# A change to a kernel

A Trainium2 kernel in raw Bass. Each change is traced through the code before it is run; then its result is given, and at the end why.

## The inputs

From the reference program:

~~~python
D_MODEL = 2048
BATCH = 1
SEQ = 256
DEPTH = 1
GRID_W = 64
CTX_LEN = 256
EPS = 1e-6
F32 = jnp.float32
SSD_D_INNER = 2048
SSD_HEADDIM = 64
SSD_HEADS = SSD_D_INNER // SSD_HEADDIM
SSD_GROUPS = 4
SSD_STATE = 128
SSD_CHUNK = 128
SSD_CONV = 5
SSD_GN = SSD_GROUPS * SSD_STATE
SSD_XBC = SSD_D_INNER + 2 * SSD_GN
HY_WIDTH = 2048
HY_ORDER = 2
HY_SHORT = 3
HY_EMB = 33
HY_BANDS = (HY_EMB - 1) // 2
HY_FILTER_HIDDEN = 64
HY_DECAY_TARGET = 1e-2
HY_FAST_DECAY_PCT = 0.3
HY_SLOW_DECAY_PCT = 1.5
N_BRANCH = 2
COL_Z = 0
COL_XBC = COL_Z + SSD_D_INNER
COL_DT = COL_XBC + SSD_XBC
COL_HY = COL_DT + 2 * SSD_HEADS
COL_GATE = COL_HY + (HY_ORDER + 1) * HY_WIDTH
IN_COLS = COL_GATE + N_BRANCH * D_MODEL
MOE_GROUPS = 4
MOE_PER_GROUP = 4
MOE_EXPERTS = MOE_GROUPS * MOE_PER_GROUP
MOE_HIDDEN = 512
MOE_TOPK = 2
kernel_name = 'hybrid_ssd_hyena_hmoe_dit_block'
~~~

The reference program's inputs, by name, type and shape:

~~~text
x: float32 [1, 256, 2048]
c: float32 [1, 2048]
ctx: float32 [1, 256, 2048]
c_ctx: float32 [2048]
ada_w: float32 [1, 2048, 12288]
ada_b: float32 [1, 12288]
norm1_g: float32 [1, 2048]
w_in: float32 [1, 2048, 15424]
ssd_conv_w: float32 [1, 5, 3072]
ssd_conv_b: float32 [1, 3072]
ssd_dt_bias: float32 [1, 2, 32]
ssd_a_log: float32 [1, 2, 32]
ssd_d: float32 [1, 32]
ssd_norm_g: float32 [1, 2048]
w_ssd_out: float32 [1, 2048, 2048]
hy_conv_w: float32 [1, 3, 6144]
hy_conv_b: float32 [1, 6144]
hy_f_w1: float32 [1, 33, 64]
hy_f_b1: float32 [1, 64]
hy_f_freq1: float32 [1, 64]
hy_f_w2: float32 [1, 64, 64]
hy_f_b2: float32 [1, 64]
hy_f_freq2: float32 [1, 64]
hy_f_w3: float32 [1, 64, 8192]
hy_bias: float32 [1, 2, 2048]
w_hy_out: float32 [1, 2048, 2048]
gate_b: float32 [1, 4096]
w_o: float32 [1, 2048, 2048]
norm2_g: float32 [1, 2048]
moe_w_rg: float32 [1, 2048, 4]
moe_b_rg: float32 [1, 4]
moe_w_re: float32 [1, 2048, 16]
moe_b_re: float32 [1, 16]
moe_w_gate: float32 [1, 16, 2048, 512]
moe_w_up: float32 [1, 16, 2048, 512]
moe_w_down: float32 [1, 16, 512, 2048]
final_g: float32 [2048]
~~~

## The kernel

This version passes the check below. Parts that the changes do not touch are left out, as marked.

~~~python
import math
from contextlib import ExitStack
import numpy as np
import concourse.bass as bass
from concourse import mybir
F32 = mybir.dt.float32
F32R = mybir.dt.float32r
ACT = mybir.ActivationFunctionType
ALU = mybir.AluOpType
AX_X = mybir.AxisListType.X
ds = bass.ds
P = 128
D = 2048
L = 256
KT = D // P
# ... lines 16 to 19 left out
HEADS, HDIM, GROUPS, STATE, CONV = 32, 64, 4, 128, 5
GH = HEADS // GROUPS
GC = GH * HDIM
XBC = D + 2 * GROUPS * STATE
XB = D + GROUPS * STATE
COL_XBC = D
COL_DT = COL_XBC + XBC
COL_HY = COL_DT + 2 * HEADS
HY_SHORT = 3
COL_GATE = COL_HY + 3 * D
FILT, EMB = 64, 33
# ... lines 31 to 33 left out
RAW, HL = 8, 4
# ... lines 35 to 42 left out
VEC_AT, _n = {}, 0
for _name, _rows in VEC_ROWS:
    VEC_AT[_name] = _n
    _n += _rows
VEC_N = _n
# ... lines 48 to 68 left out
    at = L / 2 - 0.5 - n
# ... lines 70 to 81 left out
class Steps:
    def __init__(self, sem):
        self.sem, self.base, self.i, self.per, self.local = sem, 0, None, 0, 0
# ... lines 85 to 88 left out
    def at(self, back=0):
        n = self.base + self.local - back
        return n if self.i is None else self.i * self.per + n
    def own(self, eng, ins):
        eng.wait_ge(self.sem, self.inc(ins))
    def enter(self, i, per, start=0):
        self.base, self.local, self.i, self.per = self.base + self.local - start * per, 0, i, per
# ... lines 96 to 102 left out
class Stream:
    def __init__(self, k, sem):
        self.k, self.done = k, 0
        self.full = [sem(f"raw_full{s}") for s in range(RAW)]
        self.w_used, self.hi_ready, self.lo_ready = sem("w_used"), sem("hi_ready"), sem("lo_ready")
        self.base = 0
    def slot(self, j, a):
        return self.k.raw[:, j % RAW, :].rearrange("p (a n) -> p a n", a=a)
    def hi(self, j, a):
        return self.k.w_hi[:, j % HL, :].rearrange("p (a n) -> p a n", a=a)
    def lo(self, j, a):
        return self.k.w_lo[:, j % HL, :].rearrange("p (a n) -> p a n", a=a)
    def load(self, sp, j, src):
# ... lines 116 to 122 stand in the diff
                if last and j + RAW >= per and following is None:
                    continue
                sp.wait_ge(used, i * per + (j + 1 + base))
                if j + RAW < per:
                    self.load(sp, j, src(i, j + RAW))
                elif last:
                    self.load(sp, j, following(j + RAW - per))
# ... lines 130 to 136 stand in the diff
        self.wait_full(act, i, per, j)
        act.wait_ge(self.w_used, i * per + (j + 1 + self.base))
        act.activation(self.k.w_hi[:, j % HL, :], self.k.raw[:, j % RAW, :], ACT.Copy).then_inc(self.hi_ready, 1)
    def split_lo(self, dve, i, per, j):
        dve.wait_ge(self.hi_ready, i * per + (j + 1 + self.base))
        dve.tensor_tensor(self.k.w_lo[:, j % HL, :], self.k.raw[:, j % RAW, :],
                          self.k.w_hi[:, j % HL, :].bitcast(F32), ALU.subtract).then_inc(self.lo_ready, 1)
def mm3(pe, out, lhs, rhs, start, stop):
    pe.matmul(out, lhs[0], rhs[0], start=start, stop=False)
    pe.matmul(out, lhs[0], rhs[1], start=False, stop=False)
    return pe.matmul(out, lhs[1], rhs[0], start=False, stop=stop)
def build(nc, io, consts):
    ctx = ExitStack()
    with ctx:
# ... lines 151 to 153 left out
        def place(name, shape, dt=F32, at=None):
            size = -(-4 * int(np.prod(shape[1:])) // 32) * 32
            where = addr[0] if at is None else at
            t = nc.alloc_sbuf_tensor_at(name, list(shape), dt, offset=where)
            assert where + size <= end, (name, where + size - end)
            if at is None:
                addr[0] += size
            k.where[name] = (where, where + size)
            return t
        def after(name):
            return k.where[name][1]
        def sem(name):
            return ctx.enter_context(nc.semaphore(name))
        def sems(phase, *names):
            return [sem(f"{phase}_{n}") for n in names]
        k.where = {}
        k.pool_turn = sem("pool_turn")
        k.own = Steps(sem("dve_own"))
        k.psum = [ctx.enter_context(nc.psum_tensor(f"bank{b}", [P, 512], F32)) for b in range(8)]
        k.raw = place("raw", [P, RAW, SUB])
        k.w_hi = place("w_hi", [P, HL, SUB], F32R)
        k.w_lo = place("w_lo", [P, HL, SUB], F32R)
        h_both = place("h", [P, 2, 2, KT, L], F32R)
        k.h_hi, k.h_lo = h_both[:, 0], h_both[:, 1]
# ... lines 178 to 181 left out
        k.ident, k.upper, k.lower, k.below, k.above, k.ones = (k.tri[:, n, :] for n in range(6))
        k.vcol = place("vcol", [P, VEC_SLOTS * P])
        k.modc = place("modc", [P, 2, KT, 2])
        k.cpad = place("cpad", [P, KT, 32])
        k.small = place("small", [P, 64])
        k.hmid = place("hmid", [P, L])
        free = addr[0]
        st = Stream(k, sem)
# ... lines 190 to 192 left out
        ada_w = wview(io["ada_w"][0])
        w_in = wview(io["w_in"][0])
        def ada_src(i, j):
            return ada_w[:, j // 2:j // 2 + 1, ds(i * D + (j % 2) * SUB, SUB)]
        def ada_strips(pe, bank, j, w):
            kt = j // 2
            for n in range(2):
                strip = 2 * (j % 2) + n
                mm = pe.matmul(bank[32 * strip:32 * strip + 32, :], k.cpad[:, kt, :], w[:, 0, n * 512:(n + 1) * 512],
                               start=(kt == 0), stop=(kt == KT - 1))
            return mm
# ... lines 204 to 209 left out
        def xbc_src(i, j):
            return col_src(w_in, COL_XBC, 512, i, j)
        def z_src(i, j):
            return row_src(w_in, 0, GC, i, j)
# ... lines 214 to 233 stand in the diff
                sp.dma_start(k.tri[:], consts["tri"]).then_inc(s.in_c, 16)
                for name, n in VEC_ROWS:
                    a = io[name][0] if io[name].ndim > 1 else io[name]
                    flat = a if a.ndim == 1 else (
                        a.rearrange("a n -> (a n)"))
                    src = flat[0:n * P].rearrange("(r m) -> r m", m=P)
                    r = 0
                    while r < n:
                        g = VEC_AT[name] + r
                        m = min(n - r, P - g % P)
                        sp.dma_start(rows[g % P:g % P + m, g // P, :], src[r:r + m, :]
# ... lines 245 to 253 stand in the diff
                pool.dma_start(toks[:, 0:TT, :], io["x"][0].rearrange("(t p) d -> p t d", p=P)).then_inc(s.in_tok, 16)
                pool.dma_start(toks[:, TT:2 * TT, :],
                               io["ctx"][0].rearrange("(t p) d -> p t d", p=P)).then_inc(s.in_tok, 16)
                pool.dma_start(feats[:], consts["feats"]).then_inc(s.in_small, 16)
                pool.dma_start(fw1[:], io["hy_f_w1"][0]).then_inc(s.in_small, 16)
                for half in range(2):
                    rows_ = slice(half * FILT, (half + 1) * FILT)
                    pool.dma_start(fw2[rows_, :], io["hy_f_w2"][0]).then_inc(s.in_small, 16)
# ... lines 262 to 319 stand in the diff
                act.wait_ge(s.in_tok, 32)
                for t in range(4):
                    if t:
                        act.wait_ge(own.sem, own.at())
                    own.inc(act.activation(junk[:], toks[:, t, :], ACT.Square,
# ... lines 325 to 355 stand in the diff
                    own.own(dve, dve.tensor_scalar(farg[:, 1, :], farg[:, 1, :], -ROT, None, ALU.add))
                    own.own(dve, dve.scalar_tensor_tensor(out=farg[:, 0, :], in0=farg[:, 1, :], scalar=-6.28125,
                                                          in1=farg[:, 0, :], op0=ALU.mult, op1=ALU.add))
                    own.own(dve, dve.scalar_tensor_tensor(out=farg[:, 0, :], in0=farg[:, 1, :],
                                                          scalar=-(2 * math.pi - 6.28125),
                                                          in1=farg[:, 0, :], op0=ALU.mult, op1=ALU.add))
                    own.own(dve, dve.tensor_scalar(farg[:, 0, :], farg[:, 0, :], math.pi, -math.pi, ALU.min, ALU.max))
                    dve.sem_inc(s.h1arg, 1)
                dve.wait_ge(s.act, 4)
                dve.tensor_scalar(k.small[:, 4:8], k.small[:, 0:4], 1.0 / D, EPS, ALU.mult,
                                  ALU.add).then_inc(s.norm, 1)
                dve.wait_ge(s.norm, 2)
                own.own(dve, dve.reciprocal(k.small[:, 12:16], k.small[:, 8:12]))
                for t in range(4):
                    ins = dve.tensor_scalar(toks[:, t, :], toks[:, t, :], k.small[:, 12 + t:13 + t], None, ALU.mult)
                    own.own(dve, ins)
# ... lines 372 to 418 stand in the diff
        adr = place("p3_ad", [P, 4, 64], at=after("p3_dt"))
        bc = place("p3_bc", [P, 5, HEADS], at=after("p3_ad"))
        assert after("p2_acc") <= k.where["p3_dt"][0]
        halves = place("p2_halves", [P, 64], at=after("p3_bc"))
# ... lines 423 to 460 stand in the diff
                    for t in range(4):
                        mm = pe.matmul(k.psum[7][:, t * 64:(t + 1) * 64], dtx[:, t * P:(t + 1) * P], halves[:],
                                       start=True, stop=True)
                    mm.then_inc(s.dt_tok, 1)
                def decay_sums():
                    pe.wait_ge(s.dts, 1)
# ... lines 467 to 483 left out
                    whole = k.psum[7][:, 256:320].rearrange("p (d h) -> p d h", d=2)
                    for d, (first, second) in enumerate(((3, 2), (2, 3))):
# ... lines 486 to 492 stand in the diff
                        j = 4 * p + q
                        pe.wait_ge(st.lo_ready, i * 8 + j + 1 + st.base)
                        for c in range(2):
                            for kk in range(4):
                                kt = 4 * q + kk
                                w = (st.hi(j, 4)[:, kk, c * P:(c + 1) * P], st.lo(j, 4)[:, kk, c * P:(c + 1) * P])
                                h = ((k.h_hi[:, :, kt, :], k.h_lo[:, :, kt, :]) if both else
# ... lines 500 to 506 stand in the diff
                    pe.wait_ge(s.tok_copied, i * 4 + 2 * p + 2)
                    for c in range(2):
                        for t in range(4):
# ... lines 510 to 525 stand in the diff
            def _(act):
                act.sem_inc(s.padded, 4)
                act.sem_inc(s.silud, 2)
                act.wait_ge(s.zeroed, 1)
                def copy_out(i, p, both):
                    act.wait_ge(st.w_used, i * 8 + 4 * p + 4 + HL + st.base)
                    act.wait_ge(s.conved, i * 4 + 2 * p + 2)
                    for c in range(2):
# ... lines 534 to 539 left out
                        ins.then_inc(s.padded, 1)
                def silu(i, p, both):
                    act.wait_ge(s.conved, i * 4 + 2 * p + 4)
                    if both:
                        act.wait_ge(s.turned, i * 4 + 2 * p + 2)
                    for c in range(2):
                        dst = k.xbc_act[:, 2 * p + c, :] if both else k.ct[:, 2 * p + c, :]
                        x = acc[:, c, 0:XPAD].rearrange("p (r n) -> p r n", r=ROWS)[:, :, 0:GRID_W]
                        ins = act.activation(dst[:, 0:L].rearrange("p (r n) -> p r n", r=ROWS), x, ACT.Silu)
# ... lines 549 to 557 stand in the diff
                    act.wait_ge(s.soft, 1)
                    act.activation(u4[:, 1, :], dtr[:].rearrange("p t n -> p (t n)"), ACT.Abs).then_inc(s.act, 1)
                    act.wait_ge(s.act, 2)
                    act.activation(u4[:, 1, :], u4[:, 1, :], ACT.Exp, scale=-1.0).then_inc(s.act, 1)
                    act.wait_ge(s.soft, 2)
                    act.activation(u4[:, 2, :], u4[:, 3, :], ACT.Ln).then_inc(s.act, 1)
                def decay_exps():
                    act.wait_ge(s.rest, 1)
# ... lines 566 to 595 stand in the diff
                copy_out(5, 1, False)
                silu(5, 1, False)
            @block.vector
            def _(dve):
                own = k.own
                dve.sem_inc(s.conved, 2)
                dve.sem_inc(s.tok_copied, 4)
                def conv(i, p, both):
                    dve.wait_ge(s.padded, i * 4 + 2 * p + 6)
                    dve.wait_ge(s.silud, i * 4 + 2 * p + 2)
# ... lines 606 to 612 left out
                    for tap in range(1, CONV):
                        for c in range(2):
                            dve.wait_ge(own.sem, own.at(1))
# ... lines 616 to 620 left out
                    dve.wait_ge(own.sem, own.at())
                    dve.sem_inc(s.conved, 2)
                def tokens(i, p):
                    for c in range(2):
                        dve.wait_ge(s.turned, i * 4 + 2 * p + c + 5)
# ... lines 626 to 637 stand in the diff
                    dve.wait_ge(s.bc, 48)
                    dt3 = dtr[:]
# ... lines 640 to 643 left out
                    dve.sem_inc(s.soft, 1)
                    dve.wait_ge(s.act, 3)
                    own.own(dve, dve.tensor_scalar(u4[:, 3, :], u4[:, 1, :], 1.0, None, ALU.add))
                    dve.sem_inc(s.soft, 1)
# ... lines 648 to 661 left out
                    dve.sem_inc(s.dts, 1)
                def decay_rest():
                    dve.wait_ge(s.sums, 1)
                    own.own(dve, dve.tensor_copy(u4[:, 0, 0:64], k.psum[7][:, 256:320]))
                    own.own(dve, dve.scalar_tensor_tensor(
                        out=ex[:, 4:6, :], in0=k.psum[6][:, 256:384].rearrange("p (t n) -> p t n", t=2), scalar=-1.0,
                        in1=u4[:, 0, 0:64].unsqueeze(1).to_broadcast([P, 2, 64]), op0=ALU.mult, op1=ALU.add))
# ... lines 669 to 696 stand in the diff
                conv(5, 1, False)
        st.done += 48
        st.base += 48
        ch, cl = k.where["h_hi"][0] + 4 * KT * L, k.where["h_lo"][0] + 4 * KT * L
# ... lines 701 to 725 left out
        ada_b = io["ada_b"][0:1, 2 * D:]
        ada_rows = nc.dram_tensor("ada_rows", (1, 4 * D), F32, kind="Internal").ap()
        k.ada_rows = ada_rows[0]
        with nc.Block() as block:
# ... lines 730 to 750 left out
            def _(pe):
                with pe.Fori(0, GROUPS) as g:
                    def ada(part):
                        if part == 0:
                            pe.wait_ge(s.ada_row, g + 1)
                        for j in range(4 * part, 4 * part + 4):
                            st.wait_full(pe, g, 32, j)
                            ada_strips(pe, k.psum[0], j, st.slot(j, 1)).then_inc(s.ada_used, 1)
# ... lines 759 to 779 left out
                    def between(z):
# ... lines 781 to 811 left out
            def _(act):
                act.sem_inc(s.ada_row, 1)
                with act.Fori(0, GROUPS) as g:
# ... lines 815 to 818 left out
                    def spans_b(z):
                        if z >= 2:
                            act.wait_ge(s.between, g * 4 + z - 1)
                        for h in range(4):
                            col = 4 * (z % 2) + h + HEADS
                            ins = act.activation(spans[z % 2][:, 1, h, :], k.above, ACT.Copy,
                                                 scale=adr[:, z // 2, ds(g * GH + col, 1)])
# ... lines 826 to 936 left out
        (z.gate, z.yz, z.sq, z.ms, z.root, z.scaled, z.turned, z.full, z.hi, z.lo, z.sig, z.kept, z.kept0) = sems(
            "p4", "gate", "yz", "sq", "ms", "root", "scaled", "turned", "full", "hi", "lo", "sig", "kept", "kept0")
        def gate_out_src(half, w_out):
            def src(i, j):
# ... lines 941 to 993 left out
        with nc.Block() as block:
# ... lines 995 to 998 left out
            def _(pool):
                pool.wait_ge(z.lo, GROUPS)
                pool.memset(pad[:], 0.0).then_inc(s.zeroed, 1)
                def load_filter(n):
# ... lines 1003 to 1005 left out
                    cols = slice((n // 2) * 512, (n // 2) * 512 + 512)
# ... lines 1007 to 1047 left out
            def _(pe):
# ... lines 1049 to 1061 left out
                def z_turn(i):
# ... lines 1063 to 1065 left out
                    for c in range(4):
                        for t in range(TT):
                            tr = pe.transpose(k.psum[2 + c // 2][:, (c % 2) * L + t * P:(c % 2) * L + (t + 1) * P],
                                              gz[:, t, c * P:(c + 1) * P], k.ident)
                    tr.then_inc(z.turned, 1)
                def quarter(n, q, banks, a):
                    pe.wait_ge(st.lo_ready, n + 1 + st.base)
                    for c in range(2):
                        for kk in range(4):
                            kt = 4 * q + kk
                            cols = slice(c * P, (c + 1) * P)
# ... lines 1077 to 1104 left out
                def project(b):
# ... lines 1106 to 1154 left out
                def turn(n):
                    pe.wait_ge(s.folded, n + 1)
                    if n % 2 == 0 and n:
                        pe.wait_ge(s.full, n // 2)
                    for part in range(2):
                        for c in range(4):
                            tr = pe.transpose(k.psum[4 + part][:, c * P:(c + 1) * P], fold[:, c, part, :], k.ident)
                    tr.then_inc(s.turned, 1)
# ... lines 1163 to 1454 left out
                def lows(i):
                    dve.wait_ge(s.hi, i + 1)
                    own.own(dve, dve.tensor_tensor(k.ys_lo[:, 4 * i:4 * i + 4, :], x2[:],
                                                   k.ys_hi[:, 4 * i:4 * i + 4, :].bitcast(F32), ALU.subtract))
# ... lines 1459 to 1509 left out
        LIGHT = MG - 1
# ... lines 1511 to 1518 left out
        pick = place("pick", [P, TT, LIGHT * P], at=gt1_at)
# ... lines 1520 to 1532 left out
        first = nc.alloc_sbuf_tensor_at("first", [P, MG], mybir.dt.int32, offset=after("halves8"))
# ... lines 1534 to 1543 left out
        most, rest, sel = k.small[:, 52:56], k.small[:, 56:60], k.small[:, 40:52].rearrange("p (q g) -> p q g", q=LIGHT)
# ... lines 1545 to 1548 left out
        (s.gated, s.merged, s.in_b, s.in_c, s.in_g, s.hi9, s.lo9, s.read, s.xd) = sems(
            "p7", "gated", "merged", "in_b", "in_c", "in_g", "hi9", "lo9", "read", "xd")
# ... lines 1551 to 1925 left out
                def silu(e):
                    act.wait_ge(st.w_used, gate_slab(e, 7) + 1 + HL + st.base)
                    if e:
                        act.wait_ge(s.hidt, e)
                    for t in range(tiles_of(e)):
                        ins = act.activation(sg[:, t, :], k.psum[t][:], ACT.Copy if little(e) else ACT.Silu)
                    ins.then_inc(s.silud, 1)
# ... lines 1933 to 2343 left out
def kernel(**inputs):
# ... lines 2345 to 2348 left out
    for name, value in inputs.items():
# ... lines 2350 to 2353 left out
        io[name] = nc.dram_tensor("in_" + name, a.shape, F32, kind="ExternalInput").ap()
# ... lines 2355 to 2357 left out
    io["out"] = nc.dram_tensor("out", (1, L, D), F32, kind="ExternalOutput").ap()
# ... lines 2359 to 2361 left out
~~~

## The check

Each version is built for the chip and then run in the instruction-level simulator with its race detector on. The run must end, and the outputs must be finite and agree with the reference within bounds. A version can fail by a data race, a semaphore race, a deadlock, NaN or inf, wrong values, a read of memory that it has not written, or a refusal by the build. The simulator fills memory that was never written with NaN and refuses most reads of bytes that still belong to an earlier tile.

## Change 1, to the kernel above

~~~diff
--- before.py
+++ after.py
@@ -116,7 +116,7 @@
         sp.dma_start(self.slot(j, src.shape[1]), src).then_inc(self.full[j % RAW], 16)
     def wait_full(self, eng, i, per, j):
         eng.wait_ge(self.full[j % RAW], i * (16 * per // RAW) + 16 * (self.done // RAW + j // RAW + 1))
-    def feed(self, sp, iters, per, src, used, following):
+    def feed(self, sp, iters, per, src, used, following, start=0):
         base = self.base if used is self.lo_ready else 0
         def one(i, last):
             for j in range(per):
@@ -130,7 +130,7 @@
                 else:
                     self.load(sp, j, src(i + 1, j + RAW - per))
         if iters > 1:
-            with sp.Fori(0, iters - 1) as i:
+            with sp.Fori(start, iters - 1) as i:
                 one(i, False)
         one(iters - 1, True)
     def split_hi(self, act, i, per, j):
@@ -214,20 +214,36 @@
         toks = place("p1_toks", [P, 4, D], at=free)
         mrow = place("p1_mrow", [P, 2, 512], at=after("p1_toks"))
         rows = place("p1_rows", [P, VEC_SLOTS, P], at=after("p1_mrow"))
-        junk = place("p1_junk", [P, D], at=k.where["h_lo"][0])
+        junk = place("p1_junk", [P, D], at=k.where["h_hi"][0])
         feats = place("p1_feats", [EMB, 2 * L], at=after("p1_rows"))
         fw1 = place("p1_fw1", [EMB, FILT], at=after("p1_feats"))
         fw2 = place("p1_fw2", [P, FILT], at=after("p1_fw1"))
         fvec = place("p1_fvec", [P, 4], at=after("p1_fw2"))
         farg = place("p1_farg", [P, 2, L], at=after("p1_fvec"))
         full = place("p1_full", [P, 4, 512], at=k.where["p1_toks"][0])
-        xt = place("p1_xt", [P, KT, 2 * L], at=k.where["w_hi"][0])
-        assert after("p1_xt") <= after("w_lo")
+        xt = place("p1_xt", [P, 2, KT, L], at=k.where["h_lo"][0])
+        k.xb = place("xb", [P, 4, XB], at=free)
+        k.ct = place("ct", [P, GROUPS, L], at=after("xb"))
+        k.xbc_act = place("xbc_act", [P, 4, 512], at=after("ct"))
+        wdt = place("wdt", [P, KT, 2 * HEADS], at=after("xbc_act"))
+        wdt_s = place("p1_wdt_s", [P, KT, P], F32R, at=after("wdt"))
+        assert after("p1_farg") <= k.where["wdt"][0]
+        strip_sum = k.small[:, 16:18]
         s = Box()
-        (s.in_rows, s.in_c, s.in_tok, s.in_small, s.colT, s.cols, s.cact, s.raw_used, s.mrow, s.mT, s.mod, s.act, s.h1mm, s.h1arg, s.hm, s.tokT, s.xt, s.fulls, s.hi, s.lo, s.norm) = sems(
+        (s.in_rows, s.in_c, s.in_tok, s.in_small, s.colT, s.cols, s.cact, s.raw_used, s.mrow, s.mT, s.mod, s.act, s.h1mm, s.h1arg, s.hm, s.tokT, s.xt, s.fulls, s.hi, s.lo, s.norm,
+         s.wdt, s.dt_hi, s.dt_lo) = sems(
             "p1", "in_rows", "in_c", "in_tok", "in_small", "colT", "cols", "cact", "raw_used", "mrow", "mT", "mod", "act",
-            "h1mm", "h1arg", "hm", "tokT", "xt", "fulls", "hi", "lo", "norm")
+            "h1mm", "h1arg", "hm", "tokT", "xt", "fulls", "hi", "lo", "norm", "wdt", "dt_hi", "dt_lo")
+        PER_GROUP, GROUPS1, AHEAD = 9, KT // 2, 3
+        k.steps_done = sem("p1_steps_done")
+        def first_src(n):
+            g, r = n // PER_GROUP, n % PER_GROUP
+            if r == 0:
+                return w_in[:, 2 * g:2 * g + 2, COL_XBC:COL_XBC + 512]
+            half, q = (r - 1) // 4, (r - 1) % 4
+            return ada_w[:, 4 * q:4 * q + 4, half * D + g * 256:half * D + (g + 1) * 256]
         ROT = 1.5 * 2.0 ** 23
+        st.done += 64
         with nc.Block() as block:
             @block.sync
             def _(sp):
@@ -245,9 +261,15 @@
                                      ).then_inc(s.in_c if name in ("c", "c_ctx") else s.in_rows, 16)
                         r += m
                     if name == "c_ctx":
-                        for j in range(RAW):
-                            st.load(sp, j, ada_src(0, j))
-                st.feed(sp, 2, 32, ada_src, s.raw_used, lambda j: xbc_src(0, j))
+                        for n in range(RAW):
+                            st.load(sp, n, first_src(n))
+                for n in range(RAW, PER_GROUP * GROUPS1 + RAW):
+                    g, r = (n - RAW) // PER_GROUP, (n - RAW) % PER_GROUP
+                    if r == 0:
+                        sp.wait_ge(st.lo_ready, g + 1)
+                    else:
+                        sp.wait_ge(s.raw_used, 8 * g + r)
+                    st.load(sp, n, first_src(n) if n < PER_GROUP * GROUPS1 else xbc_src(1, n - PER_GROUP * GROUPS1))
             n_rows_dma = sum((VEC_AT[n] + m - 1) // P - VEC_AT[n] // P + 1 for n, m in VEC_ROWS[2:])
             @block.gpsimd
             def _(pool):
@@ -262,58 +284,90 @@
                     for n, name in enumerate(["hy_f_b1", "hy_f_freq1", "hy_f_b2", "hy_f_freq2"]):
                         pool.dma_start(fvec[rows_, n:n + 1],
                                        io[name].rearrange("a m -> m a")).then_inc(s.in_small, 16)
+                pool.dma_start(wdt[:], w_in[:, :, COL_DT:COL_HY]).then_inc(s.wdt, 16)
             @block.tensor
             def _(pe):
+                pe.sem_inc(st.w_used, HL)
                 pe.wait_ge(s.in_c, 48)
                 pe.transpose(k.psum[4][:, 0:2 * KT], rows[0:2 * KT, 0, :], k.tri[0:2 * KT, 0, 0:2 * KT]).then_inc(s.colT, 1)
                 pe.wait_ge(s.cact, 1)
-                def ada(i, slabs):
-                    for j in slabs:
-                        st.wait_full(pe, i, 32, j)
-                        ada_strips(pe, k.psum[i], j, st.slot(j, 1)).then_inc(s.raw_used, 1)
-                def columns(i):
-                    pe.wait_ge(s.mrow, i + 1)
-                    out = k.psum[7][:, i * 32:(i + 1) * 32].rearrange("p (b v n) -> p b v n", b=4, v=2)
-                    pick = k.ident.rearrange("p (n m) -> p m n", m=32)[:, 0:2, :]
+                def ada(g):
+                    if g >= 2:
+                        pe.wait_ge(s.mrow, g - 1)
+                    bank = k.psum[4 + 2 * (g % 2)]
+                    for r in range(1, PER_GROUP):
+                        n = PER_GROUP * g + r
+                        half, q = (r - 1) // 4, (r - 1) % 4
+                        pe.wait_ge(st.full[n % RAW], 16 * (n // RAW + 1))
+                        for m in range(4):
+                            mm = pe.matmul(bank[32 * m:32 * m + 32, half * 256:(half + 1) * 256], k.cpad[:, 4 * q + m, :],
+                                           st.slot(n, 4)[:, m, :], start=(q == 0), stop=(q == 3))
+                        mm.then_inc(s.raw_used, 1)
+                def columns(g):
+                    pe.wait_ge(s.mrow, g + 1)
                     for b in range(4):
-                        mm = pe.matmul(out[:, b, :, :], mrow[:, i, b * P:(b + 1) * P], pick, start=True, stop=True)
+                        mm = pe.matmul(k.psum[7][:, g * 8 + 2 * b:g * 8 + 2 * b + 2], mrow[:, g % 2, b * P:(b + 1) * P],
+                                       strip_sum, start=True, stop=True)
                     mm.then_inc(s.mT, 1)
                 def tokens(kt):
-                    if kt == 0:
-                        pe.wait_ge(s.norm, 4)
-                    if kt >= 2:
-                        pe.wait_ge(s.xt, kt - 1)
+                    if kt >= 4:
+                        pe.wait_ge(s.xt, kt - 3)
                     for t in range(4):
-                        tr = pe.transpose(k.psum[2 + kt % 2][:, t * P:(t + 1) * P],
+                        tr = pe.transpose(k.psum[kt % 4][:, t * P:(t + 1) * P],
                                           toks[:, t, kt * P:(kt + 1) * P], k.ident)
                     tr.then_inc(s.tokT, 1)
-                ada(0, range(16))
+                def project(g):
+                    pe.wait_ge(st.lo_ready, g + 1)
+                    pe.wait_ge(s.lo, 2 * g + 2)
+                    for kk in range(2):
+                        kt = 2 * g + kk
+                        h = k.h_hi[:, :, kt, :], k.h_lo[:, :, kt, :]
+                        for c in range(4):
+                            cols = slice(c * P, (c + 1) * P)
+                            mm = mm3(pe, k.psum[c][:], (st.hi(g, 2)[:, kk, cols], st.lo(g, 2)[:, kk, cols]), h,
+                                     kt == 0, kt == KT - 1)
+                    mm.then_inc(st.w_used, 1)
+                    for kt in (2 * g, 2 * g + 1):
+                        pe.matmul(k.psum[5][:], wdt_s[:, kt, :], k.h_hi[:, :, kt, :], start=(kt == 0), stop=False)
+                        mm = pe.matmul(k.psum[5][:], wdt_s[:, kt, :], k.h_lo[:, :, kt, :], start=False, stop=(kt == KT - 1))
+                    if g == GROUPS1 - 1:
+                        mm.then_inc(k.steps_done, 1)
+                ada(0)
                 pe.wait_ge(s.in_rows, 16 * n_rows_dma)
                 for g in range(VEC_SLOTS):
                     m = min(P, VEC_N - g * P)
-                    pe.transpose(k.psum[4][:, g * P:g * P + m], rows[0:m, g, :],
+                    pe.transpose(k.psum[5][:, g * P:g * P + m], rows[0:m, g, :],
                                  k.tri[0:m, 0, 0:m]).then_inc(s.colT, 1)
                 pe.wait_ge(s.in_small, 16 * 12)
                 for half in range(2):
-                    mm = pe.matmul(k.psum[5][half * FILT:(half + 1) * FILT, 0:L], fw1[:],
+                    mm = pe.matmul(k.psum[7][half * FILT:(half + 1) * FILT, 256:512], fw1[:],
                                    feats[:, half * L:(half + 1) * L], start=True, stop=True)
                 mm.then_inc(s.h1mm, 1)
-                ada(0, range(16, 32))
-                pe.wait_ge(s.hm, 1)
-                for half in range(2):
-                    rows_ = slice(half * FILT, (half + 1) * FILT)
-                    mm = pe.matmul(k.psum[6][rows_, 0:L], fw2[rows_, :], k.hmid[rows_, :], start=True, stop=True)
-                mm.then_inc(s.h1mm, 1)
+                ada(1)
+                pe.wait_ge(s.norm, 4)
                 for kt in range(KT):
-                    ada(1, range(2 * kt, 2 * kt + 2))
                     tokens(kt)
-                    if kt == 7:
-                        columns(0)
-                columns(1)
+                columns(0)
+                pe.wait_ge(s.xt, KT)
+                pe.wait_ge(s.cols, 4)
+                pe.wait_ge(s.dt_lo, 1)
+                for g in range(2, GROUPS1):
+                    ada(g)
+                    columns(g - 1)
+                    project(g - 2)
+                    if g == 3:
+                        pe.wait_ge(s.hm, 1)
+                        for half in range(2):
+                            rows_ = slice(half * FILT, (half + 1) * FILT)
+                            mm = pe.matmul(k.psum[7][rows_, 256:512], fw2[rows_, :], k.hmid[rows_, :], start=True, stop=True)
+                        mm.then_inc(s.h1mm, 1)
+                columns(GROUPS1 - 1)
+                project(GROUPS1 - 2)
+                project(GROUPS1 - 1)
             @block.scalar
             def _(act):
                 own = Steps(s.act)
-                act.wait_ge(s.cols, 2)
+                act.wait_ge(s.cols, 3)
                 act.activation(k.cpad[:, :, 0:2].rearrange("p kt v -> p v kt"),
                                k.vcol[:, VEC_AT["c"]:VEC_AT["c"] + 2 * KT].rearrange("p (v kt) -> p v kt", v=2),
                                ACT.Silu).then_inc(s.cact, 1)
@@ -325,31 +379,43 @@
                                            accum_out=k.small[:, t:t + 1]))
                 act.wait_ge(s.norm, 1)
                 act.activation(k.small[:, 8:12], k.small[:, 4:8], ACT.Sqrt).then_inc(s.norm, 1)
-                act.wait_ge(s.h1arg, 1)
-                act.activation(k.hmid[:], farg[:, 0, :], ACT.Sin).then_inc(s.hm, 1)
-                act.wait_ge(s.h1arg, 2)
-                act.activation(k.hmid[:], farg[:, 0, :], ACT.Sin).then_inc(s.hm, 1)
+                act.wait_ge(s.wdt, 16)
+                act.activation(wdt_s[:, :, 0:64], wdt[:], ACT.Copy).then_inc(s.dt_hi, 1)
                 for kt in range(KT):
                     act.wait_ge(s.tokT, kt + 1)
-                    act.activation(xt[:, kt, :], k.psum[2 + kt % 2][:], ACT.Copy).then_inc(s.xt, 1)
-                act.wait_ge(s.mod, 4)
-                act.wait_ge(s.xt, KT)
-                for kt in range(KT):
-                    for v in range(2):
-                        ins = act.activation(k.h_hi[:, v, kt, :], xt[:, kt, v * L:(v + 1) * L], ACT.Identity,
-                                             bias=k.modc[:, 0, kt, v:v + 1], scale=k.modc[:, 1, kt, v:v + 1])
-                    ins.then_inc(s.hi, 1)
+                    act.activation(xt[:, :, kt, :], k.psum[kt % 4][:].rearrange("p (v n) -> p v n", v=2),
+                                   ACT.Copy).then_inc(s.xt, 1)
+                def slab_high(m):
+                    act.wait_ge(st.full[m], 16 * (m + 1))
+                    act.wait_ge(st.w_used, m + 1)
+                    act.activation(k.w_hi[:, m % HL, :], k.raw[:, m, :], ACT.Copy).then_inc(st.hi_ready, 1)
+                for g in range(GROUPS1):
+                    slab_high(g)
+                    if g in (0, 4):
+                        act.wait_ge(s.h1arg, 1 if g == 0 else 2)
+                        act.activation(k.hmid[:], farg[:, 0, :], ACT.Sin).then_inc(s.hm, 1)
+                    act.wait_ge(s.mod, 2 * g + 2)
+                    for kt in (2 * g, 2 * g + 1):
+                        for v in range(2):
+                            ins = act.activation(k.h_hi[:, v, kt, :], xt[:, v, kt, :], ACT.Identity,
+                                                 bias=k.modc[:, 0, kt, v:v + 1], scale=k.modc[:, 1, kt, v:v + 1])
+                        ins.then_inc(s.hi, 1)
+                for j in range(AHEAD):
+                    st.split_hi(act, 1, 8, j)
             @block.vector
             def _(dve):
                 own = k.own
                 dve.memset(k.cpad[:], 0.0).then_inc(s.cols, 1)
+                dve.wait_ge(s.in_c, 48)
+                dve.tensor_reduce(strip_sum, k.ident.rearrange("p (n m) -> p m n", m=32)[:, 0:2, :], AX_X,
+                                  ALU.add).then_inc(s.cols, 1)
                 dve.wait_ge(s.colT, 1)
                 dve.tensor_copy(k.vcol[:, 0:2 * KT], k.psum[4][:, 0:2 * KT]).then_inc(s.cols, 1)
-                def mod_rows(i):
-                    dve.wait_ge(s.raw_used, i * 32 + 32)
-                    dve.tensor_copy(mrow[:, i, :], k.psum[i][:]).then_inc(s.mrow, 1)
+                def mod_rows(g):
+                    dve.wait_ge(s.raw_used, 8 * g + 8)
+                    dve.tensor_copy(mrow[:, g % 2, :], k.psum[4 + 2 * (g % 2)][:]).then_inc(s.mrow, 1)
                 def sine_argument(bank, b, freq):
-                    own.own(dve, dve.tensor_scalar(farg[:, 0, :], bank[:, 0:L], fvec[:, b:b + 1],
+                    own.own(dve, dve.tensor_scalar(farg[:, 0, :], bank, fvec[:, b:b + 1],
                                                    fvec[:, freq:freq + 1], ALU.add, ALU.mult))
                     own.own(dve, dve.tensor_scalar(farg[:, 1, :], farg[:, 0, :], 1.0 / (2 * math.pi), None, ALU.mult))
                     own.own(dve, dve.tensor_scalar(farg[:, 1, :], farg[:, 1, :], ROT, None, ALU.add))
@@ -372,47 +438,60 @@
                 dve.sem_inc(s.norm, 2)
                 dve.wait_ge(s.colT, 1 + VEC_SLOTS)
                 dve.wait_ge(s.cact, 1)
-                dve.tensor_copy(k.vcol[:, 0:VEC_N], k.psum[4][:, 0:VEC_N]).then_inc(s.cols, 1)
+                dve.tensor_copy(k.vcol[:, 0:VEC_N], k.psum[5][:, 0:VEC_N]).then_inc(s.cols, 1)
+                dve.wait_ge(s.dt_hi, 1)
+                dve.tensor_tensor(wdt_s[:, :, 64:P], wdt[:], wdt_s[:, :, 0:64].bitcast(F32),
+                                  ALU.subtract).then_inc(s.dt_lo, 1)
+                mod_rows(0)
                 dve.wait_ge(s.h1mm, 1)
-                sine_argument(k.psum[5], 0, 1)
-                dve.wait_ge(s.h1mm, 2)
-                sine_argument(k.psum[6], 2, 3)
-                mod_rows(0)
+                sine_argument(k.psum[7][:, 256:512], 0, 1)
                 mod_rows(1)
-                dve.wait_ge(s.mT, 2)
-                m = k.psum[7][:, 0:4 * KT].rearrange("p (h b v n) -> p h v n b", h=2, b=4, v=2)
-                bias = k.vcol[:, VEC_AT["ada_b"]:VEC_AT["ada_b"] + 2 * KT].rearrange("p (h n b) -> p h n b", h=2, b=4)
-                for v in range(2):
-                    dve.tensor_tensor(k.modc[:, :, :, v].rearrange("p h (n b) -> p h n b", b=4), m[:, :, v, :, :], bias,
+                bias = k.vcol[:, VEC_AT["ada_b"]:VEC_AT["ada_b"] + 2 * KT].rearrange("p (h kt) -> p h kt", h=2)
+                gain = k.vcol[:, VEC_AT["norm1_g"]:VEC_AT["norm1_g"] + KT]
+                def mod_columns(g):
+                    dve.wait_ge(s.mT, g + 1)
+                    if g == 0:
+                        dve.wait_ge(s.cols, 4)
+                    two = slice(2 * g, 2 * g + 2)
+                    m = k.psum[7][:, g * 8:(g + 1) * 8].rearrange("p (h b v) -> p h b v", h=2, b=2)
+                    dve.tensor_tensor(k.modc[:, :, two, :], m, bias[:, :, two].unsqueeze(3).to_broadcast([P, 2, 2, 2]),
                                       ALU.add).then_inc(s.mod, 1)
-                dve.wait_ge(s.mod, 2)
-                gain = k.vcol[:, VEC_AT["norm1_g"]:VEC_AT["norm1_g"] + KT]
-                for v in range(2):
-                    dve.scalar_tensor_tensor(out=k.modc[:, 1, :, v], in0=k.modc[:, 1, :, v], scalar=1.0,
-                                             in1=gain, op0=ALU.add, op1=ALU.mult).then_inc(s.mod, 1)
-                dve.wait_ge(s.mod, 4)
-                dve.wait_ge(s.cols, 3)
-                dve.wait_ge(s.xt, KT)
+                    dve.wait_ge(s.mod, 2 * g + 1)
+                    dve.scalar_tensor_tensor(out=k.modc[:, 1, two, :], in0=k.modc[:, 1, two, :], scalar=1.0,
+                                             in1=gain[:, two].unsqueeze(2).to_broadcast([P, 2, 2]), op0=ALU.add,
+                                             op1=ALU.mult).then_inc(s.mod, 1)
+                    dve.wait_ge(s.mod, 2 * g + 2)
                 def modulated(kt):
                     if kt >= 4:
                         dve.wait_ge(s.lo, kt - 3)
                     for v in range(2):
-                        dve.tensor_scalar(full[:, kt % 4, v * L:(v + 1) * L], xt[:, kt, v * L:(v + 1) * L],
+                        dve.tensor_scalar(full[:, kt % 4, v * L:(v + 1) * L], xt[:, v, kt, :],
                                           k.modc[:, 1, kt, v:v + 1], k.modc[:, 0, kt, v:v + 1],
                                           ALU.mult, ALU.add).then_inc(s.fulls, 1)
-                modulated(0)
-                for kt in range(KT):
-                    if kt + 1 < KT:
-                        modulated(kt + 1)
+                def lows(kt):
                     dve.wait_ge(s.fulls, 2 * kt + 2)
                     dve.wait_ge(s.hi, kt + 1)
                     dve.tensor_tensor(k.h_lo[:, :, kt, :], full[:, kt % 4, :].rearrange("p (v n) -> p v n", v=2),
                                       k.h_hi[:, :, kt, :].bitcast(F32), ALU.subtract).then_inc(s.lo, 1)
-        st.done += 64
-        k.xb = place("xb", [P, 4, XB], at=free)
-        k.ct = place("ct", [P, GROUPS, L], at=after("xb"))
-        k.xbc_act = place("xbc_act", [P, 4, 512], at=after("ct"))
-        wdt = place("wdt", [P, KT, 2 * HEADS], at=after("xbc_act"))
+                def slab_low(m):
+                    dve.wait_ge(st.hi_ready, m + 1)
+                    dve.tensor_tensor(k.w_lo[:, m % HL, :], k.raw[:, m, :], k.w_hi[:, m % HL, :].bitcast(F32),
+                                      ALU.subtract).then_inc(st.lo_ready, 1)
+                dve.wait_ge(s.xt, KT)
+                for g in range(GROUPS1):
+                    if g >= 1 and g + 1 < GROUPS1:
+                        mod_rows(g + 1)
+                    mod_columns(g)
+                    slab_low(g)
+                    for kt in (2 * g, 2 * g + 1):
+                        modulated(kt)
+                    for kt in (2 * g, 2 * g + 1):
+                        lows(kt)
+                    if g == 3:
+                        dve.wait_ge(s.h1mm, 2)
+                        sine_argument(k.psum[7][:, 256:512], 2, 3)
+                for j in range(AHEAD):
+                    st.split_lo(dve, 1, 8, j)
         pad = place("p2_pad", [P, 2, XPAD + CPAD], at=after("wdt"))
         acc = place("p2_acc", [P, 2, CH_XC], at=after("p2_pad"))
         dtr = place("p3_dt", [P, 4, 64], at=after("wdt") + 6 * 4 * GC)
@@ -423,38 +502,28 @@
         dtx = place("p2_dtx", [P, 512], at=k.where["wdt"][0])
         ex = place("p3_ex", [P, 8, 64], at=after("p2_dtx"))
         u4 = place("p2_u", [P, 4, 256], at=k.where["ct"][0])
-        wdt_s = place("p2_wdt_s", [P, KT, P], F32R, at=free + 4 * 512)
         s = Box()
         (s.padded, s.conved, s.silud, s.turned, s.tok_copied, s.zeroed,
-         s.wdt, s.bc, s.dt_hi, s.dt_lo, s.dt_mm, s.dt_sb, s.dt_tok, s.soft, s.act, s.dts, s.sums, s.rest,
+         s.bc, s.dt_sb, s.dt_tok, s.soft, s.act, s.dts, s.sums, s.rest,
          s.exps) = sems(
-            "p2", "padded", "conved", "silud", "turned", "tok_copied", "zeroed", "wdt", "bc", "dt_hi", "dt_lo", "dt_mm",
+            "p2", "padded", "conved", "silud", "turned", "tok_copied", "zeroed", "bc",
             "dt_sb", "dt_tok", "soft", "act", "dts", "sums", "rest", "exps")
         with nc.Block() as block:
             @block.sync
             def _(sp):
-                sp.dma_start(wdt[:], w_in[:, :, COL_DT:COL_HY]).then_inc(s.wdt, 16)
                 sp.dma_start(bc[:, 0:2, :], io["ssd_dt_bias"].rearrange("a b h -> a (b h)")[0]
                              .partition_broadcast(P).rearrange("p (b h) -> p b h", b=2)).then_inc(s.bc, 16)
                 sp.dma_start(bc[:, 2:4, :], io["ssd_a_log"].rearrange("a b h -> a (b h)")[0]
                              .partition_broadcast(P).rearrange("p (b h) -> p b h", b=2)).then_inc(s.bc, 16)
                 sp.dma_start(bc[:, 4, :], io["ssd_d"][0].partition_broadcast(P)).then_inc(s.bc, 16)
-                st.feed(sp, 6, 8, xbc_src, st.lo_ready, lambda j: ada_src(2, j))
+                st.feed(sp, 6, 8, xbc_src, st.lo_ready, lambda j: ada_src(2, j), start=1)
             @block.gpsimd
             def _(pool):
                 pool.memset(pad[:], 0.0).then_inc(s.zeroed, 1)
                 pool.tensor_tensor(halves[:], k.ident[:, 0:64], k.ident[:, 64:P], ALU.add).then_inc(s.zeroed, 1)
             @block.tensor
             def _(pe):
-                pe.sem_inc(st.w_used, HL)
                 pe.sem_inc(s.turned, 4)
-                def steps():
-                    pe.wait_ge(s.dt_lo, 1)
-                    for kt in range(KT):
-                        pe.matmul(k.psum[5][:], wdt_s[:, kt, :], k.h_hi[:, :, kt, :], start=(kt == 0), stop=False)
-                        mm = pe.matmul(k.psum[5][:], wdt_s[:, kt, :], k.h_lo[:, :, kt, :], start=False,
-                                       stop=(kt == KT - 1))
-                    mm.then_inc(s.dt_mm, 1)
                 def step_tokens():
                     pe.wait_ge(s.zeroed, 2)
                     pe.wait_ge(s.dt_sb, 1)
@@ -486,7 +555,7 @@
                         pe.matmul(whole[:, d, :], k.ones, a[:, first, d, :], start=True, stop=False)
                         mm = pe.matmul(whole[:, d, :], k.ones, a[:, second, d, :], start=False, stop=True)
                     mm.then_inc(s.sums, 1)
-                def project(i, p, both, between=()):
+                def project(i, p, both, between):
                     pe.wait_ge(s.padded, i * 4 + 2 * p + 2)
                     n = 512 if both else L
                     for q in range(4):
@@ -500,7 +569,7 @@
                                      (k.h_hi[:, 0, kt, :], k.h_lo[:, 0, kt, :]))
                                 mm = mm3(pe, k.psum[2 * p + c][:, 0:n], w, h, kt == 0, kt == KT - 1)
                         mm.then_inc(st.w_used, 1)
-                        if q < len(between):
+                        if q in between:
                             between[q]()
                 def turn(i, p):
                     pe.wait_ge(s.silud, i * 4 + 2 * p + 4)
@@ -510,16 +579,21 @@
                             tr = pe.transpose(k.psum[4 + 2 * p + c][:, t * P:(t + 1) * P],
                                               k.xbc_act[:, 2 * p + c, t * P:(t + 1) * P], k.ident)
                         tr.then_inc(s.turned, 1)
+                def first_turn():
+                    pe.wait_ge(s.dt_sb, 1)
+                    turn(0, 0)
+                def second_turn():
+                    pe.wait_ge(s.exps, 1)
+                    turn(0, 1)
                 def body(i, first=False, last=False):
-                    project(i, 0, not last, (steps, step_tokens) if first else ())
+                    project(i, 0, not last, {0: step_tokens, 2: first_turn, 3: decay_sums} if first else {})
                     if not first:
                         turn(i - 1, 1)
-                    project(i, 1, not last, (decay_sums,) if first else ())
+                    project(i, 1, not last, {1: second_turn} if first else {})
                     if not last:
                         turn(i, 0)
-                body(0, first=True)
-                pe.wait_ge(s.exps, 1)
-                with pe.Fori(1, 5) as i:
+                body(1, first=True)
+                with pe.Fori(2, 5) as i:
                     body(i)
                 body(5, last=True)
             @block.scalar
@@ -549,9 +623,6 @@
                         if both:
                             ins = act.activation(dst[:, L:2 * L], acc[:, c, XPAD:XPAD + L], ACT.Silu)
                         ins.then_inc(s.silud, 1)
-                def step_highs():
-                    act.wait_ge(s.wdt, 16)
-                    act.activation(wdt_s[:, :, 0:64], wdt[:], ACT.Copy).then_inc(s.dt_hi, 1)
                 def softplus():
                     act.wait_ge(s.bc, 48)
                     act.activation(bc[:, 2:4, :], bc[:, 2:4, :], ACT.Exp).then_inc(s.act, 1)
@@ -566,30 +637,33 @@
                     for a, b in ((0, 4), (6, 8)):
                         act.activation(ex[:, a:b, :].rearrange("p n h -> p (n h)"), k.psum[6][:, a * 64:b * 64], ACT.Exp)
                     act.activation(ex[:, 4:6, :], ex[:, 4:6, :], ACT.Exp).then_inc(s.exps, 1)
-                def body(i, first=False, last=False):
+                def body(i, last=False):
                     st.split_hi(act, i, 8, 0)
-                    if not first:
-                        silu(i - 1, 0, True)
+                    silu(i - 1, 0, True)
                     for j in (1, 2):
                         st.split_hi(act, i, 8, j)
-                        if first and j == 1:
-                            step_highs()
-                    if not first:
-                        copy_out(i - 1, 1, True)
+                    copy_out(i - 1, 1, True)
                     for j in (3, 4):
                         st.split_hi(act, i, 8, j)
-                    if not first:
-                        silu(i - 1, 1, True)
-                    st.split_hi(act, i, 8, 5)
-                    if first:
-                        softplus()
-                    st.split_hi(act, i, 8, 6)
+                    silu(i - 1, 1, True)
+                    for j in (5, 6):
+                        st.split_hi(act, i, 8, j)
                     copy_out(i, 0, not last)
                     st.split_hi(act, i, 8, 7)
-                    if first:
-                        decay_exps()
-                body(0, first=True)
-                with act.Fori(1, 5) as i:
+                act.wait_ge(st.w_used, 8 + HL)
+                copy_out(0, 0, True)
+                st.split_hi(act, 1, 8, 3)
+                silu(0, 0, True)
+                copy_out(0, 1, True)
+                st.split_hi(act, 1, 8, 4)
+                softplus()
+                st.split_hi(act, 1, 8, 5)
+                silu(0, 1, True)
+                st.split_hi(act, 1, 8, 6)
+                decay_exps()
+                st.split_hi(act, 1, 8, 7)
+                copy_out(1, 0, True)
+                with act.Fori(2, 5) as i:
                     body(i)
                 body(5, last=True)
                 silu(5, 0, False)
@@ -626,12 +700,8 @@
                         dve.tensor_copy(k.xb[:, :, ds(i * 512 + (2 * p + c) * P, P)],
                                         k.psum[4 + 2 * p + c][:].rearrange("p (t n) -> p t n", t=4)
                                         ).then_inc(s.tok_copied, 1)
-                def step_lows():
-                    dve.wait_ge(s.dt_hi, 1)
-                    dve.tensor_tensor(wdt_s[:, :, 64:P], wdt[:], wdt_s[:, :, 0:64].bitcast(F32),
-                                      ALU.subtract).then_inc(s.dt_lo, 1)
                 def step_copy():
-                    dve.wait_ge(s.dt_mm, 1)
+                    dve.wait_ge(k.steps_done, 1)
                     dve.tensor_copy(dtx[:], k.psum[5][:]).then_inc(s.dt_sb, 1)
                 def softplus():
                     dve.wait_ge(s.dt_tok, 1)
@@ -669,28 +739,30 @@
                     dve.tensor_scalar(ex[:, 4:6, :], ex[:, 4:6, :], 0.0, None, ALU.min).then_inc(s.rest, 1)
                     dve.wait_ge(s.exps, 1)
                     own.own(dve, dve.tensor_tensor(ex[:, 2:6, :], ex[:, 2:6, :], dtr[:], ALU.mult))
-                def body(i, first=False, last=False):
+                def body(i, last=False):
                     for j in range(4):
                         st.split_lo(dve, i, 8, j)
-                        if first and j == 1:
-                            step_lows()
-                    if not first:
-                        tokens(i - 1, 0)
-                        conv(i - 1, 1, True)
-                    else:
-                        step_copy()
+                    tokens(i - 1, 0)
+                    conv(i - 1, 1, True)
                     for j in range(4, 8):
                         st.split_lo(dve, i, 8, j)
-                        if first and j == 5:
-                            softplus()
-                    if not first:
-                        tokens(i - 1, 1)
+                    tokens(i - 1, 1)
                     conv(i, 0, not last)
-                    if first:
-                        decay_rest()
-                body(0, first=True)
-                with dve.Fori(1, 5) as i:
-                    own.enter(i, 20, 1)
+                step_copy()
+                conv(0, 0, True)
+                st.split_lo(dve, 1, 8, 3)
+                softplus()
+                st.split_lo(dve, 1, 8, 4)
+                conv(0, 1, True)
+                tokens(0, 0)
+                st.split_lo(dve, 1, 8, 5)
+                decay_rest()
+                st.split_lo(dve, 1, 8, 6)
+                st.split_lo(dve, 1, 8, 7)
+                tokens(0, 1)
+                conv(1, 0, True)
+                with dve.Fori(2, 5) as i:
+                    own.enter(i, 20, 2)
                     body(i)
                     own.leave(5)
                 body(5, last=True)
~~~

### Trace

1. The diff, hunk by hunk.
- `feed` gains `start`, used as `sp.Fori(start, iters - 1)`.
- Phase 1 placement: `junk` moves to `h_hi` and `xt` becomes `[P, 2, KT, L]` at `h_lo`. `xb`, `ct`, `xbc_act`, `wdt` and `wdt_s` are placed before block 1. `strip_sum` is `k.small[:, 16:18]`, new semaphores `wdt`, `dt_hi`, `dt_lo` and `k.steps_done` appear, and `st.done += 64` moves ahead of the block.
- `first_src(n)`: nine slabs per group. r = 0 is an xbc weight slab, r = 1..8 are ada slabs.
- SP: eight initial loads, then n = 8..79, each behind a wait on `st.lo_ready` or `s.raw_used`.
- Pool: loads `wdt` in block 1.
- PE: `ada(g)` into banks 4 and 6, `columns(g)` into bank 7, `tokens` through banks 0-3, `project(g)` into banks 0-3 and 5.
- ACT: `wdt_s` highs, `xt` copies, `slab_high`, `h_hi`, and three `split_hi` calls ahead.
- DVE: `strip_sum`, `mod_rows`, `mod_columns`, `slab_low`, `modulated`, `lows`, and three `split_lo` calls ahead.
- Block 2: starts at i = 1, with tile 0's convolution and turns interleaved by hand. The dt matmuls are gone from it.

2. `feed(..., start=1)` in block 2. The loop covers i = 1..4 and then `one(5, True)`. Each trip waits `lo_ready >= 8i + j + 1`, so the first is 9. Block 1 makes `lo_ready` 8 if all eight `slab_low` calls run. The numbers agree.

3. Placement. SUB is 1024, from `ds(i * D + (j % 2) * SUB, SUB)`. `xt` takes 2·16·256·4 = 32 KiB, exactly the size of `h_lo`. `lows(kt)` writes `h_lo[:, :, kt, :]`, the same bytes as `xt[:, :, kt, :]`. Their readers are ACT's Identity, closed by `dve.wait_ge(s.hi, kt + 1)`, and `modulated(kt)`, closed by `dve.wait_ge(s.fulls, 2 * kt + 2)`. `junk` in `h_hi` is used only by the Squares, and ACT passes `s.norm` 1, which follows `s.act` 4, before any `h_hi` write.
`xb` 40 KiB, `ct` 4 KiB and `xbc_act` 8 KiB put `wdt` at free + 52 KiB. `toks` 32, `mrow` 4, `rows` at most 2 (bank 5 holds VEC_N columns), `feats` 2, `farg` 2 and under 1 KiB of small tiles come to below 43 KiB. The new assert holds.

4. Load counts. 80 loads over 8 slots give 10 per slot, or 160 on each `full`. `split_hi(act, 1, 8, j)` waits 1·16 + 16·(64//8 + 0 + 1) = 160 for j = 0. For the weight slabs, n = 9m has slot 9m % 8 = m and fill m + 1, matching `act.wait_ge(st.full[m], 16 * (m + 1))`. The arithmetic of thresholds is sound.

5. Can SP always refill in time for PE? The waits are
`for n in range(RAW, PER_GROUP * GROUPS1 + RAW): g, r = (n - RAW) // PER_GROUP, (n - RAW) % PER_GROUP`
`if r == 0: sp.wait_ge(st.lo_ready, g + 1)`.
`RAW, HL = 8, 4`, PER_GROUP = 9. First trip: n = 8, n − 8 = 0, so g = 0, r = 0, and SP waits `lo_ready >= 1` before loading slab 8 into slot 0. Slab 8 is `first_src(8)`: g = 0, r = 8, half = 1, q = 3, the last ada slab of group 0. The eight initial loads are n = 0..7: one xbc slab and only seven ada slabs.

6. Who needs slab 8? PE's `ada(0)` runs `for r in range(1, PER_GROUP)`, r = 1..8, n = 1..8. At n = 8 it executes `pe.wait_ge(st.full[0], 16 * (8 // 8 + 1))`, that is 32. Slot 0 has one load, value 16, until SP issues n = 8. PE therefore stops inside `ada(0)` with `raw_used` at 7.

7. Who raises `lo_ready` to 1? In block 1 the incrementers are `slab_low(m)` and the final `st.split_lo` calls, both on DVE. DVE's program before `slab_low(0)` contains:
- `dve.wait_ge(s.colT, 1 + VEC_SLOTS)`: only the first of those increments precedes `ada(0)` on PE. The rest come from the transposes after it.
- `mod_rows(0)`: `dve.wait_ge(s.raw_used, 8)`, which is the increment of slab 8 itself.
- `dve.wait_ge(s.xt, KT)`: needs `tokens`, after `ada(0)` and `ada(1)` on PE.
Each one depends on PE leaving `ada(0)`. PE waits for SP's load 8, SP waits for `lo_ready` 1, and DVE waits for PE. The cycle is closed.

8. Could a prior increment of `lo_ready` open it? The old block 2 fed with `st.lo_ready` and `base` 0, waiting `i * per + (j + 1 + base)`. PE's `quarter` and `project` waits have the same form. `pe.sem_inc(st.w_used, HL)` raises another semaphore. Lines 190 to 192, just after `st = Stream(k, sem)`, are left out, but an initial credit there would make those passing waits one slab early. Every printed line of block 1 leaves the value at 0.

9. Could another queue load slab 8? Pool's block loads tokens, features and `wdt` only. DMA loads of `raw` come from SP alone, and SP's waits stand in program order, so no later load passes. The loop is static, so it has no schedule that escapes.

10. Is this only a first-trip effect? Middle trip g = 3: n = 35 is r = 8 of group 3. SP waits for n − 8 = 27, which is r = 0 of group 3, so `lo_ready >= 4`. `slab_low(3)` comes after `mod_rows(4)`, which needs `raw_used` 40, hence all of `ada(3)` and `ada(4)`. Last trip g = 7: n = 71 waits `lo_ready >= 8`, while DVE has `mod_columns(7)` before `slab_low(7)`, needing `mrow` 7 from `ada(7)`. The same cycle recurs in every group.

11. Does something fail before the stall? DVE's `strip_sum` reads `k.ident` after `dve.wait_ge(s.in_c, 48)` and writes columns 16:18, clear of the norm columns 0:16. `s.cols` then goes 1, 2, 3, and ACT's `wait_ge(s.cols, 3)` follows the copy of the c columns. PE's seven ada slabs have loaded data and write bank 4, whose `colT` transpose was already read by DVE, ordered through `cols` 3 and `cact` 1. The squares and the norm chain use only `toks`, `junk` and `small`. Nothing in this prefix races or reads unwritten bytes.

12. Build legality of new operands. `tensor_reduce` takes `[P, 2, 4]` to `[P, 2]` on SBUF. `columns` multiplies `[128, 128]` by `[128, 2]` into 8 columns per group, 64 columns of bank 7 in all, clear of 256:512. The ada matmuls write 32-partition strips within one bank, 256 columns each. `mod_columns` has one PSUM input and three free dims, and a VectorE instruction may take one PSUM tensor. No refusal follows from the printed lines.

13. Block 2's counts: `w_used` 4 + 8 = 12 equals `act.wait_ge(st.w_used, 8 + HL)`, and `step_copy` is behind `k.steps_done`. These are reached only if block 1 ends, which step 7 rules out.

14. Weighing. The certain fault, met first on every schedule, is the three-way wait at slab 8: SP on `lo_ready` 1, PE on `full[0]` 32, DVE on `colT`, then `raw_used` 8. It is independent of timing. The forecast is that the kernel hangs in block 1, reported as a deadlock.

Verdict before the run: it deadlocks (chance of passing: 3 in 100).

### Result

The version deadlocked.

~~~text
DeadlockException: Deadlock detected!
simulate(): machine quiescent with 52 timeline(s) still parked — deadlock:
  core 0 I-100: parked on SemWait { wait: SyncWait { sync_type: semaphore, id: 112, ant_name: Some("lo_ready"), wait_mode: sem_ge_imm, wait_value: Some(1), wait_reg: None }, receive_overhead_ns: 0 }
  core 0 I-1110: parked on SemWait { wait: SyncWait { sync_type: semaphore, id: 117, ant_name: Some("p1_colT"), wait_mode: sem_ge_imm, wait_value: Some(5), wait_reg: None }, receive_overhead_ns: 11 }
  core 0 I-1332: parked on SemWait { wait: SyncWait { sync_type: semaphore, id: 96, ant_name: Some("barrier_Pool_Activation_PE_DVE_SP_gather"), wait_mode: sem_ge_imm, wait_value: Some(4), wait_reg: None }, receive_overhead_ns: 8 }
  core 0 I-302: parked on SemWait { wait: SyncWait { sync_type: semaphore, id: 102, ant_name: Some("raw_full0"), wait_mode: sem_ge_imm, wait_value: Some(32), wait_reg: None }, receive_overhead_ns: 29 }
[cut]
~~~

## Trying a fix

Step 7 found this: `lo_ready` 1 is SP's wait before slab 8, and `p1_colT` 5 DVE's; `raw_full0` 32 is PE's, inside `ada(0)`. The repair must run `slab_high(g)` and `slab_low(g)` before any wait needing `ada(g)` complete, in every group.

~~~diff
--- before.py
+++ after.py
@@ -382,14 +382,17 @@
                 act.wait_ge(s.wdt, 16)
                 act.activation(wdt_s[:, :, 0:64], wdt[:], ACT.Copy).then_inc(s.dt_hi, 1)
+                def slab_high(m):
+                    act.wait_ge(st.full[m], 16 * (m + 1))
+                    act.wait_ge(st.w_used, m + 1)
+                    act.activation(k.w_hi[:, m % HL, :], k.raw[:, m, :], ACT.Copy).then_inc(st.hi_ready, 1)
+                slab_high(0)
+                slab_high(1)
                 for kt in range(KT):
                     act.wait_ge(s.tokT, kt + 1)
                     act.activation(xt[:, :, kt, :], k.psum[kt % 4][:].rearrange("p (v n) -> p v n", v=2),
                                    ACT.Copy).then_inc(s.xt, 1)
-                def slab_high(m):
-                    act.wait_ge(st.full[m], 16 * (m + 1))
-                    act.wait_ge(st.w_used, m + 1)
-                    act.activation(k.w_hi[:, m % HL, :], k.raw[:, m, :], ACT.Copy).then_inc(st.hi_ready, 1)
                 for g in range(GROUPS1):
-                    slab_high(g)
+                    if g >= 1 and g + 1 < GROUPS1:
+                        slab_high(g + 1)
                     if g in (0, 4):
                         act.wait_ge(s.h1arg, 1 if g == 0 else 2)
@@ -437,4 +440,9 @@
                     own.own(dve, ins)
                 dve.sem_inc(s.norm, 2)
+                def slab_low(m):
+                    dve.wait_ge(st.hi_ready, m + 1)
+                    dve.tensor_tensor(k.w_lo[:, m % HL, :], k.raw[:, m, :], k.w_hi[:, m % HL, :].bitcast(F32),
+                                      ALU.subtract).then_inc(st.lo_ready, 1)
+                slab_low(0)
                 dve.wait_ge(s.colT, 1 + VEC_SLOTS)
                 dve.wait_ge(s.cact, 1)
@@ -446,4 +454,5 @@
                 dve.wait_ge(s.h1mm, 1)
                 sine_argument(k.psum[7][:, 256:512], 0, 1)
+                slab_low(1)
                 mod_rows(1)
                 bias = k.vcol[:, VEC_AT["ada_b"]:VEC_AT["ada_b"] + 2 * KT].rearrange("p (h kt) -> p h kt", h=2)
@@ -474,14 +483,10 @@
                     dve.tensor_tensor(k.h_lo[:, :, kt, :], full[:, kt % 4, :].rearrange("p (v n) -> p v n", v=2),
                                       k.h_hi[:, :, kt, :].bitcast(F32), ALU.subtract).then_inc(s.lo, 1)
-                def slab_low(m):
-                    dve.wait_ge(st.hi_ready, m + 1)
-                    dve.tensor_tensor(k.w_lo[:, m % HL, :], k.raw[:, m, :], k.w_hi[:, m % HL, :].bitcast(F32),
-                                      ALU.subtract).then_inc(st.lo_ready, 1)
                 dve.wait_ge(s.xt, KT)
                 for g in range(GROUPS1):
                     if g >= 1 and g + 1 < GROUPS1:
+                        slab_low(g + 1)
                         mod_rows(g + 1)
                     mod_columns(g)
-                    slab_low(g)
                     for kt in (2 * g, 2 * g + 1):
                         modulated(kt)
~~~

Slab 9g + 8 now waits for a split that precedes `mod_rows(g)`, so the cycle opens in all eight groups. `slab_high(g + 1)` needs `project(g - 3)`, which PE issues before `ada(g)`; four split slots suffice, and `lo_ready` still totals 8 before the three advance splits. The remaining risk is a fault hidden by the hang: bank 7's shared columns or block 2's left-out counts. The printed thresholds agree, so passing is likelier than not. Chance of passing: 77 in 100.

The patched version failed with a data race.

~~~text
PsumBankConflict: PSUM bank conflict (core 0): PE WRITE(bank7) and the earlier DVE READ(bank7) both use PSUM bank 7, partitions 0-31, and nothing orders them: the earlier instruction is DVE instruction #43 and engine PE is only synchronized with DVE instructions through #41. Two engines may not access one 2048-byte PSUM bank within the same 32-partition quadrant at the same time, reads included and whether or not their bytes overlap (here partitions 0-127 on DVE and 0-63 on PE): the bank is one single-ported RAM per partition and the hardware does not arbitrate. On trn2 the NEFF runs to completion and NRT reports TRAINIUM_NC_ERROR_TYPE_PSUM_COLLISION (NRT_EXEC_COMPLETED_WITH_ERR, code 1004), a colliding read can return corrupted data and a colliding Activation or DVE write is mostly dropped; measured for every pairing of a PE write, an Activation read or write and a DVE read or write in one block, clean across quadrants and across banks. Order the two with a semaphore wait, or put them on different banks. (neuron-cc's scheduler fences such pairs, in a pass concourse does not run; Til
~~~

### A second try, on top of the first

The slab deadlock is gone, and a bank 7 race it hid shows; the first forecast named it only as a risk. Counted through the printed DVE lines, #41 is `slab_low(3)`, #42 `mod_rows(3)` and #43 the `tensor_tensor` of `mod_columns(2)`, which reads `k.psum[7]`. The write on partitions 0-63 is the first `fw2` matmul, at g == 3. PE has `lo_ready` 4 through SP's load of slab 35, hence #41, and nothing later. Change 1 put the filter product and the ada columns in one bank. `columns(7)` has the same slip: `mrow` 8 is `mod_rows(7)`, before `mod_columns(6)`, and no later slab orders it. Earlier `columns` calls are ordered only through slab loads. The repair makes PE wait for the read's own increment of `s.mod`, 2g + 1.

~~~diff
--- before.py
+++ after.py
@@ -306,4 +306,6 @@
                 def columns(g):
                     pe.wait_ge(s.mrow, g + 1)
+                    if g:
+                        pe.wait_ge(s.mod, 2 * g - 1)
                     for b in range(4):
                         mm = pe.matmul(k.psum[7][:, g * 8 + 2 * b:g * 8 + 2 * b + 2], mrow[:, g % 2, b * P:(b + 1) * P],
@@ -358,4 +360,5 @@
                     if g == 3:
                         pe.wait_ge(s.hm, 1)
+                        pe.wait_ge(s.mod, 5)
                         for half in range(2):
                             rows_ = slice(half * FILT, (half + 1) * FILT)
~~~

`s.mod` 5 is the read of `mod_columns(2)`, fed by `columns(2)`, which PE has already issued; `columns(g)` waits likewise for a read fed by `columns(g - 1)`. No wait looks forward, so no cycle arises. Both sine reads are followed by a `slab_low` that gates PE's next bank 7 write. Banks 0 to 6 have printed waits around each reuse. What could still fail is block 2 where lines are left out, a moderate risk. Chance of passing: 80 in 100.

The patched version passed the check.

The run confirms that the race reported at the `fw2` write is gone and that block 1 ends; the patched version was not run on a chip. The two patches together cure both faults and keep change 1's interleaving. It gives up the overlap of that write with the read in `mod_columns(2)`. The wait in `columns` was not tested alone: it adds needed order at g = 7, while for g = 1 to 6 slab loads already gave it.

## Why change 1 failed

The first rule comes from the code: the consumer that frees a slot must not itself wait for work that needs the slab which refills that slot. Before the change `st.feed` in block 1 waited on `s.raw_used` alone. PE raised it after each slab, so no refill waited for a split on ACT or DVE. `w_used` starts at `HL`, so the first four splits need no projection; each later slab m of the eight needs `project(m - 4)`, which PE issues before `ada(m)`.

The second rule is the Trainium skill's, in its page on PSUM: two engines may not access one bank and quadrant at once, whichever columns they use. Before the change the `fw2` product went to bank 6, and DVE read bank 7 only after `s.mT` 2, when both `columns` calls had finished.

A chip would hang too in the failing version: the three waits are in the program and no increment can satisfy them. The hang guide in the Trainium skill lists an unsatisfiable set of semaphore waits as a cause. A chip was not run.

The trace in hindsight. The forecast was right; steps 5 to 7 decided it. Step 10 is false in "needing mrow 7 from ada(7)": `columns(7)` waits `s.mrow` 8, and `mod_rows(7)` waits `raw_used` 64. The cycle there still holds. Step 2 counts 8 for `lo_ready`, but the three `split_lo` calls in block 1 bring it to 11; its waits still pass. Step 8 rested partly on the left-out lines 190 to 192; the message settles that doubt, since `lo_ready` had not reached 1. Step 9 is false in "only": Pool also loads `fw1`, `fw2` and `fvec`, but none of these goes to `raw`, so its conclusion holds. Step 12 compared only columns of bank 7. It did not ask whether PE's writes and DVE's reads of that bank are ordered. The failing run stalls before either touches it; the first try's run showed a write and a read that are not, and the patched version orders them.

To carry over. When a ring carries slabs with different consumers, check that the consumer which frees a slot does not wait for work of another engine that needs the slab refilling that slot. Count the preload against the first group: here eight slots served a group of nine, so the ninth slab had to wait for a split. When results move into one PSUM bank, check the order of every two accesses by different engines in one 32-partition quadrant of it, even where their columns are apart.
